# A change to a kernel

A Trainium2 kernel in raw Bass. Each change is traced through the code before it is run; then its result is given, and at the end why.

## The inputs

From the reference program:

~~~python
D_MODEL = 1024
BATCH = 1
SEQ = 1024
DEPTH = 1
GDN_HEADS = 4
GDN_DK = 128
GDN_DV = 128
GDN_CONV = 4
GDN_CHUNK = 64
HG_HEADS = 4
HG_DF = 128
HG_DI = 128
HG_CHUNK = 16
N_BRANCH = 2
NORM_EPS = 1e-6
GDN_QK = GDN_HEADS * GDN_DK
GDN_V = GDN_HEADS * GDN_DV
HG_F = HG_HEADS * HG_DF
HG_I = HG_HEADS * HG_DI
SPLIT_SIZES = [2 * GDN_QK + GDN_V,
               GDN_HEADS,
               GDN_HEADS,
               GDN_V,
               HG_F,
               HG_F,
               HG_I,
               HG_I,
               N_BRANCH * D_MODEL]
IN_COLS = sum(SPLIT_SIZES)
SPLIT_IDX = [int(v) for v in np.cumsum(SPLIT_SIZES)[:-1]]
kernel_name = "hybrid_gdn_hgrn2_gated_merge"
_drawn_inputs = setup_inputs
def setup_inputs(seed: int = 0) -> dict:
    key = jax.random.key(seed)
    ks = jax.random.split(key, 12)
    f32 = jnp.float32
    x = jax.random.normal(ks[0], (BATCH, SEQ, D_MODEL), f32)
    norm_w = 1.0 + 0.02 * jax.random.normal(ks[1], (DEPTH, D_MODEL), f32)
    w_in = jax.random.normal(ks[2], (DEPTH, D_MODEL, IN_COLS), f32) * D_MODEL ** -0.5
    conv_w = jax.random.normal(ks[3], (DEPTH, GDN_CONV, 2 * GDN_QK + GDN_V), f32) * GDN_CONV ** -0.5
    a_log = jnp.log(jax.random.uniform(ks[4], (DEPTH, GDN_HEADS), f32, 1.0, 16.0))
    dt = jnp.exp(jax.random.uniform(ks[5], (DEPTH, GDN_HEADS), f32, np.log(1e-3), np.log(1e-1)))
    dt_bias = dt + jnp.log(-jnp.expm1(-dt))
    gdn_norm_w = 1.0 + 0.02 * jax.random.normal(ks[6], (DEPTH, GDN_DV), f32)
    hg_lb_logits = 0.1 * jax.random.normal(ks[7], (DEPTH, HG_F), f32)
    hg_norm_w = 1.0 + 0.02 * jax.random.normal(ks[8], (DEPTH, HG_DI), f32)
    w_branch = jax.random.normal(ks[9], (DEPTH, N_BRANCH, GDN_V, D_MODEL), f32) * GDN_V ** -0.5
    w_out = jax.random.normal(ks[10], (DEPTH, D_MODEL, D_MODEL), f32) * D_MODEL ** -0.5
    final_norm_w = 1.0 + 0.02 * jax.random.normal(ks[11], (D_MODEL,), f32)
    return {"x": x, "norm_w": norm_w, "w_in": w_in, "conv_w": conv_w, "a_log": a_log,
            "dt_bias": dt_bias, "gdn_norm_w": gdn_norm_w, "hg_lb_logits": hg_lb_logits,
            "hg_norm_w": hg_norm_w, "w_branch": w_branch, "w_out": w_out,
            "final_norm_w": final_norm_w}
def setup_inputs(seed=0):
    import zlib
    import numpy as np
    out = dict(_drawn_inputs(seed))
    spreads = {}
    factors = {'norm_w': 3.095, 'gdn_norm_w': 8.0, 'hg_norm_w': 8.0, 'final_norm_w': 2.827}
    for name, (base, spread) in spreads.items():
        noise = np.random.default_rng([zlib.crc32(name.encode()), seed]).standard_normal(out[name].shape)
        drawn = base * np.exp(spread * noise) if base else spread * noise
        out[name] = __import__('jax').numpy.asarray(drawn.astype(out[name].dtype))
    for name, factor in factors.items():
        out[name] = (out[name] * factor).astype(out[name].dtype)
    return out
~~~

## The kernel

This version passes the check below. Parts that the changes do not touch are left out, as marked.

~~~python
from contextlib import ExitStack
import concourse.bass as bass
from concourse import mybir
F32 = mybir.dt.float32
F32R = mybir.dt.float32r
I32 = mybir.dt.int32
ALU = mybir.AluOpType
ACT = mybir.ActivationFunctionType
P = 128
TOK = 1024
DM = 1024
NT = TOK // P
KS = DM // P
H = 4
HALF = 512
EPS = 1e-6
LV = 7
QSCALE = float(P) ** -0.5
MM = 3 * KS
S_AB, S_QKV, S_HQF, S_HI, S_ZA, S_ZB, S_MERGE = 0, 1, 13, 21, 25, 29, 33
S_OUT = S_MERGE + 3 * KS
# ... lines 22 to 30 left out
ALL_GROUPS = first_group(S_OUT)
def bass_hybrid_gdn_hgrn2(nc, xT, xtok, w_tiles, params, fnorm, consts, out):
    with ExitStack() as ctx:
# ... lines 34 to 36 left out
            def sb(name, shape, dt=F32):
                size = 4
                for n in shape[1:]:
                    size *= n
                t = place(name, shape, dt, top[0])
                top[0] += (size + 31) // 32 * 32
                return t
# ... lines 44 to 47 left out
        sb = stack(top)
        xhi = sb("xhi", [P, KS, TOK], F32R)
        xlo = sb("xlo", [P, KS, TOK], F32R)
# ... lines 51 to 57 left out
        ones = sb("ones", [P, P])
        prm = sb("prm", [P, 64])
        gb_col = sb("gb_col", [P, NT, 2, H])
        col = sb("col", [P, 64])
        ident, tri, pair_mask = cst[:, 0:P], cst[:, P:2 * P], cst[:, 2 * P:3 * P]
        inv_mask = cst[:, 3 * P:3 * P + (LV - 1) * 64].rearrange("p (l n) -> p l n", n=64)
        hg_mask = cst[:, 3 * P + (LV - 1) * 64:].rearrange("p (l n) -> p l n", n=64)
        nw, cw = prm[:, 0:KS], prm[:, 8:56].rearrange("p (c j) -> p c j", j=4)
        gnw, hnw, lbl = prm[:, 56:57], prm[:, 57:58], prm[:, 58:62]
        alog, dtb = prm[0:H, 62:63], prm[0:H, 63:64]
        eps, one = col[:, 0:1], col[:, 1:2]
        nega = col[0:H, 2:3]
        lb, omlb, lbe = col[:, 4:8], col[:, 8:12], col[:, 16:20]
        gcs, gle, kdc = col[:, 12:16], col[:, 16:20], col[:, 20:24]
# ... lines 72 to 74 left out
        X = place("X", [P, 9, 3 * HALF], F32, arena)
        xraw = place("xraw", [P, KS, TOK], F32, arena)
        work = arena + 56 * 1024
        w1 = [work]
# ... lines 79 to 84 stand in the diff
        ab1 = sb("ab1", [H, TOK])
        ab2 = sb("ab2", [H, TOK])
# ... lines 87 to 99 stand in the diff
        vnew = sb("vnew", [P, H, P])
        S = sb("S", [P, H, P])
        U = [sb(f"U{i}", [P, H, P]) for i in range(1, LV)]
        w3 = [work]
        sb = stack(w3)
# ... lines 105 to 111 stand in the diff
        FF = [sb(f"FF{i}", [P, H, P]) for i in range(2)]
        TOT = sb("TOT", [P, H * P])
        HA = sb("HA", [P, H, P])
        kdt = sb("kdt", [P, H, P])
        HS = sb("HS", [P, H, P])
# ... lines 117 to 122 left out
        merged = [place(f"merged{d}", [P, TOK], F32, mat[d]) for d in range(KS)]
# ... lines 124 to 131 left out
        B = [ctx.enter_context(nc.psum_tensor(f"bank{i}", [P, HALF], F32)) for i in range(8)]
# ... lines 133 to 136 left out
        x_sq, x_hi, x_lo, sq_added = sem("x_sq"), sem("x_hi"), sem("x_lo"), sem("sq_added")
# ... lines 138 to 140 left out
        acc_out = [sem("acc_out0"), sem("acc_out1")]
# ... lines 142 to 144 left out
        tap_done, conv_done, silu_done = sem("tap_done"), sem("conv_done"), sem("silu_done")
        ab_row, ab_act, gb_row, gb_turned = sem("ab_row"), sem("ab_act"), sem("gb_row"), sem("gb_turned")
        sq_done, ssq_done, rs_done, qk_norm = sem("sq_done"), sem("ssq_done"), sem("rs_done"), sem("qk_norm")
        gcum_done, gcs_out, dif_done, kv_turned, att_done = (
            sem("gcum_done"), sem("gcs_out"), sem("dif_done"), sem("kv_turned"), sem("att_done"))
        dec_done, egr_done, kdc_done, v_out = sem("dec_done"), sem("egr_done"), sem("kdc_done"), sem("v_out")
# ... lines 151 to 155 left out
        kd_ready = sem("kd_ready")
        ks_done, x0_done, tx_done, vn_done = sem("ks_done"), sem("x0_done"), sem("tx_done"), sem("vn_done")
        o_done, su_done, s_ready, oa_out = sem("o_done"), sem("su_done"), sem("s_ready"), sem("oa_out")
        hi_turned, hi_out = sem("hi_turned"), sem("hi_out")
        o_sq, o_ss, o_rs, o_nrm = sem("o_sq"), sem("o_ss"), sem("o_rs"), sem("o_nrm")
# ... lines 161 to 168 left out
        m_hi, m_lo = sem("m_hi"), sem("m_lo")
        out_done, h_res, h_rs, h_out = sem("out_done"), sem("h_res"), sem("h_rs"), sem("h_out")
# ... lines 171 to 187 left out
        def totals(lv, t, g=None):
# ... lines 189 to 205 left out
        def leave(eng):
            eng.drain().then_inc(phase, 1)
        def enter(eng, n):
            eng.wait_ge(phase, 4 * n)
# ... lines 210 to 244 left out
        def _(pe):
            def gemm(s, n0=0, n1=2 * MM):
                for n in range(n0, n1):
                    half, m = divmod(n, MM)
                    k, term = divmod(m, 3)
                    g = first_group(s) + half
                    if n == 0:
                        pe.wait_ge(w_hi, s + 1)
                        pe.wait_ge(w_lo, s + 1)
                    if m == 0 and s > S_QKV:
                        pe.wait_ge(acc_out[g % 2], g // 2)
                    w = wlo if term == 2 else whi
                    x = xlo if term == 1 else xhi
                    mm = nc.tensor.matmul(B[g % 2][:], w[s % RING][:, k, :], x[:, k, HALF * half:HALF * (half + 1)],
                                          start=(m == 0), stop=(m == MM - 1))
                    if m == MM - 1:
                        mm.then_inc(acc_done, 1)
            def square_sums(src, banks):
# ... lines 263 to 268 stand in the diff
            for k in range(KS):
                pe.wait_ge(x_hi, k + 1)
# ... lines 271 to 281 left out
            for half in range(2):
                pe.wait_ge(sq_added, KS - 1 + half)
                nc.tensor.matmul(B[2 + half][:], ones[:], sqa[:, HALF * half:HALF * (half + 1)],
                                 start=True, stop=True).then_inc(ss_done, 1)
            gemm(S_QKV, 12)
# ... lines 287 to 292 stand in the diff
                    for t in range(NT):
                        mm = nc.tensor.transpose(B[4][:, 64 * t:64 * (t + 1)], gb[:, P * t:P * (t + 1)],
                                                 ident[0:64, 0:64])
                    mm.then_inc(gb_turned, 1)
            leave(pe)
            fed = [0] * NT
            def fill(t, n, upto=2 * MM):
# ... lines 300 to 322 stand in the diff
                for h in range(H):
                    mm = nc.tensor.matmul(B[3][:, P * h:P * (h + 1)], TT[:, h, :], X0[:, P * h:P * (h + 1)],
                                          start=True, stop=True)
                mm.then_inc(tx_done, 1)
            def outputs(t):
                pe.wait_ge(vn_done, t + 1)
                if t < NT - 1:
                    pe.wait_ge(egr_done, t + 2)
# ... lines 331 to 335 left out
                mm.then_inc(o_done, 1)
                for h in range(H):
# ... lines 338 to 348 stand in the diff
                if t:
                    new_values(t - 1)
                pe.wait_ge(qk_norm, t + 1)
                for h in range(H):
                    both = X[:, t + 1, 0:2 * HALF].rearrange("p (g h n) -> p g h n", g=2, h=H)[:, :, h, :]
                    mm = nc.tensor.matmul(B[6 + h // 2][:, 256 * (h % 2):256 * (h % 2 + 1)],
                                          qkv(t)[:, H + h, :], both, start=True, stop=True)
                mm.then_inc(att_done, 1)
                pe.wait_ge(dif_done, t + 1)
                for i, b in ((1, 2), (2, 4)):
                    for h in range(H):
                        mm = nc.tensor.transpose(B[b][:, P * h:P * (h + 1)], qkv(t)[:, H * i + h, :], ident)
                mm.then_inc(kv_turned, 1)
                fill(t, 3)
# ... lines 363 to 371 left out
                for lv in range(1, LV):
# ... lines 373 to 413 left out
                    if lv == 4:
                        pe.wait_ge(kg_done, 2 * (t + 1))
                        pe.wait_ge(s_ready, t + 1)
                        if last:
                            pe.wait_ge(kd_ready, t + 1)
                        else:
                            pe.wait_ge(rs_done, 2 * (t + 2))
# ... lines 421 to 424 left out
                fill(t, 2 * MM, upto)
            fill(NT - 1, 2)
            new_values(NT - 1)
            fill(NT - 1, 6)
# ... lines 429 to 441 stand in the diff
                    if turn_hi:
# ... lines 443 to 454 left out
            for t in range(NT):
                fed = [MM * (t % 2) + (12 if t == 0 else 0)]
                def fill(n):
                    n = min(n, MM * (t % 2 + 1) - fed[0])
                    gemm(S_ZA + t // 2, fed[0], fed[0] + n)
                    fed[0] += n
# ... lines 461 to 503 left out
                mm.then_inc(hs_done, 1)
# ... lines 505 to 515 stand in the diff
                gemm(S_MERGE + 3 * d + 1)
                s = S_MERGE + 3 * d + 2
# ... lines 518 to 522 left out
                for half in range(2):
                    part = slice(HALF * half, HALF * (half + 1))
                    for br in range(2):
                        g = first_group(s) + 2 * half + br
                        pe.wait_ge(acc_out[g % 2], g // 2)
# ... lines 528 to 535 left out
            def out_product(t, k, e, last):
                hi, lo = wout(k)
                for term in range(3):
                    m = xlo if term == 1 else xhi
                    w = lo if term == 2 else hi
                    mm = nc.tensor.matmul(B[t][:], m[:, k, P * t:P * (t + 1)], w[:, HALF * e:HALF * (e + 1)],
# ... lines 542 to 558 stand in the diff
            if s < S_OUT + RING:
                return whi[s % RING][:], wlo[s % RING][:]
            k = s - S_OUT
            cut = "p (k n) -> p k n"
            return wohi[:, k, :].rearrange(cut, k=KS), wolo[:, k, :].rearrange(cut, k=KS)
        def split_waits(eng, s):
            eng.wait_ge(s_w[s % 2], 16 * (s // 2 + 1))
            if s >= S_OUT + RING:
                eng.wait_ge(acc_done, ALL_GROUPS)
# ... lines 568 to 570 left out
        def _(act):
            def link(ins, n=[0]):
                n[0] += 1
                ins.then_inc(astep, 1)
                act.wait_ge(astep, n[0])
            def split_hi(s):
                split_waits(act, s)
                nc.scalar.activation(split_target(s)[0], wraw[s % 2][:], ACT.Identity).then_inc(w_hi, 1)
# ... lines 579 to 582 left out
            for k in range(KS):
                act.wait_ge(s_x[k], 16)
                nc.scalar.activation(xhi[:, k, :], xraw[:, k, :], ACT.Identity, scale=nw[:, k:k + 1]).then_inc(x_hi, 1)
                if k >= 2:
                    act.wait_ge(sq_added, k - 1)
                nc.scalar.activation(sqx[k % 2][:], xraw[:, k, :], ACT.Square).then_inc(x_sq, 1)
            split_hi(1)
            for half in range(2):
                act.wait_ge(ss_done, half + 1)
                part = rms[:, HALF * half:HALF * (half + 1)]
                link(nc.scalar.activation(part, B[2 + half][:], ACT.Ln, bias=eps, scale=1.0 / DM))
                nc.scalar.activation(part, part, ACT.Exp, scale=-0.5).then_inc(rms_done, 1)
# ... lines 595 to 605 stand in the diff
                c = s - S_QKV
                dst = X[:, 4 * half + 1:4 * half + 5, P * c:P * (c + 1)]
                nc.scalar.activation(dst, conv[half][:].rearrange("p (t n) -> p t n", n=P),
                                     ACT.Silu).then_inc(silu_done, 1)
            for u in range(2 * (S_HQF - S_QKV)):
                c, half = divmod(u, 2)
                out_of_bank(act, 2 * S_QKV + u)
                if u >= 2:
# ... lines 614 to 650 stand in the diff
                    nc.scalar.activation(vtok[:], B[4][:], ACT.Identity).then_inc(v_out, 1)
                if t:
                    act.wait_ge(o_done, t)
                    nc.scalar.activation(X[:, t - 1, 2 * HALF:3 * HALF], B[5][:], ACT.Identity).then_inc(oa_out, 1)
# ... lines 655 to 659 left out
                for lv in range(1, LV - 1 if t < NT else 1):
# ... lines 661 to 663 left out
                    if lv == 1 and t < NT - 1:
                        norm(t + 1, 0)
                    if lv == 3:
                        split_hi(S_HQF + t + 2)
                    if lv == 4 and t < NT - 1:
# ... lines 669 to 688 stand in the diff
                    hi_copy(u - 1)
            hi_copy(NT - 1)
            leave(act)
            enter(act, 3)
# ... lines 693 to 695 left out
            def forget(t):
# ... lines 697 to 699 left out
                nc.scalar.activation(KR[t % 2][:], tile, ACT.Sigmoid, scale=-1.0).then_inc(hf_sig, 1)
                nc.scalar.activation(FF[t % 2][:], tile, ACT.Sigmoid).then_inc(hf_sig, 1)
            forget(0)
            for t in range(NT):
# ... lines 704 to 712 left out
                nc.scalar.activation(X[:, 0:4, P * t:P * (t + 1)], B[6][:].rearrange("p (h n) -> p h n", n=P),
                                     ACT.Identity).then_inc(ob_out, 1)
# ... lines 715 to 726 stand in the diff
                nc.scalar.activation(yhi[0][:, h, :].rearrange("p (t n) -> p t n", n=P),
                                     X[:, 0:NT, 2 * HALF + P * h:2 * HALF + P * (h + 1)], ACT.Identity).then_inc(y_hi, 1)
            act.wait_ge(y_lo, H)
            for h in range(H):
                nc.scalar.activation(yhi[1][:, h, :], X[:, h, 0:TOK], ACT.Identity).then_inc(y_hi, 1)
            for d in range(KS):
                for r in range(2):
                    for half in range(2):
# ... lines 735 to 751 stand in the diff
                act.wait_ge(h_res, NT + t + 1)
                link(nc.scalar.activation(scr[:], hres[t][:], ACT.Square, accum_out=ssh[:, t, 0:1]))
                link(nc.scalar.activation(rh[:, t:t + 1], ssh[:, t, 0:1], ACT.Ln, bias=eps, scale=1.0 / DM))
                nc.scalar.activation(rh[:, t:t + 1], rh[:, t:t + 1], ACT.Exp, scale=-0.5).then_inc(h_rs, 1)
        @block.gpsimd
        def _(pool):
            def split_lo(s):
                split_waits(pool, s)
                pool.wait_ge(w_hi, s + 1)
                hi, lo = split_target(s)
                nc.gpsimd.tensor_tensor(lo, wraw[s % 2][:], hi.bitcast(F32), ALU.subtract).then_inc(w_lo, 1)
            nc.gpsimd.memset(ones[:], 1.0)
            nc.gpsimd.memset(one, 1.0)
            nc.gpsimd.memset(eps, EPS).then_inc(setup, 1)
            for s in range(S_HQF + 2):
# ... lines 767 to 780 stand in the diff
                for i in (1, 0):
                    part = X[:, t + 1, HALF * i:HALF * (i + 1)]
                    nc.gpsimd.tensor_tensor(part, part, egr[t % 2][:].rearrange("p h n -> p (h n)"),
                                            ALU.mult).then_inc(kg_done, 1)
# ... lines 785 to 813 left out
            for t in range(NT):
                pool.wait_ge(hf_f, t + 1)
                for lv in range(LV):
# ... lines 817 to 819 left out
                    for g in range(2):
                        pool.wait_ge(hl_psum, hlevel(t, lv, g))
                        k_even = blocks(KR[t % 2][:, pair(g), :], s)[:, :, 0, :]
                        nc.gpsimd.tensor_tensor(k_even, k_even,
                                                totals(lv, t, g)[:, :, 1:2].broadcast_to([P, 128 // s, s]),
                                                ALU.mult).then_inc(k_upd, 1)
                    if lv == 2 and t < NT - 1:
                        complement(t + 1)
                if t % 2:
                    split_lo(S_ZA + t // 2 + 2)
                if t:
                    z_apply(t - 1)
# ... lines 832 to 841 stand in the diff
                split_lo(s)
        @block.vector
        def _(dve):
            V = nc.vector
            steps = [0]
            def link(ins):
                steps[0] += 1
                ins.then_inc(dstep, 1)
                dve.wait_ge(dstep, steps[0])
            def take(g, dst, rows_=P):
                dve.wait_ge(acc_done, g + 1)
                half = g % 2
                r = rms[0:rows_, HALF * half:HALF * (half + 1)]
                b = B[half + (4 if g < 2 else 0)][0:rows_, :]
                if len(dst.shape) == 3:
                    r, b = (a.rearrange("p (t n) -> p t n", n=P) for a in (r, b))
                V.tensor_tensor(dst, b, r, ALU.mult).then_inc(acc_out[half], 1)
# ... lines 859 to 879 left out
            def decays(n):
                if n == 0:
                    dve.wait_ge(acc_out[0], 1)
                    dve.wait_ge(acc_out[1], 1)
                    V.tensor_scalar(ab1[:], ab[0:H, :], dtb, 0.0, ALU.add, ALU.max)
                    link(V.tensor_scalar(ab2[:], ab[0:H, :], dtb, None, ALU.add))
                    link(V.tensor_scalar(gb[0:H, :], ab2[:], -1.0, None, ALU.mult))
                    V.tensor_tensor(ab2[:], ab2[:], gb[0:H, :], ALU.min).then_inc(ab_row, 1)
                elif n == 1:
                    dve.wait_ge(ab_act, 1)
                    link(V.tensor_scalar(nega, nega, -1.0, None, ALU.mult))
                    dve.wait_ge(ab_act, 3)
                    link(V.tensor_tensor(ab1[:], ab1[:], ab2[:], ALU.add))
                    V.tensor_scalar(gb[0:H, :], ab1[:], nega, None, ALU.mult).then_inc(gb_row, 1)
                elif n == 2:
                    dve.wait_ge(ab_act, 4)
                    link(V.tensor_scalar(ab[32:32 + H, :], ab[32:32 + H, :], 1.0, None, ALU.add))
                    V.reciprocal(gb[32:32 + H, :], ab[32:32 + H, :]).then_inc(gb_row, 1)
                elif n == 3:
                    link(V.reciprocal(lb, lbe))
                    link(V.tensor_tensor(lbe, lbe, lb, ALU.mult))
                    link(V.tensor_tensor(lb, lbe, lbe, ALU.subtract))
                    V.tensor_scalar(omlb, lb, -1.0, 1.0, ALU.mult, ALU.add)
                elif n == 8:
# ... lines 904 to 927 stand in the diff
                V.scalar_tensor_tensor(out=q, in0=q, scalar=QSCALE, in1=sq[:, 0, :], op0=ALU.mult,
                                       op1=ALU.mult).then_inc(qk_norm, 1)
            def norm_k(t):
                dve.wait_ge(rs_done, 2 * t + 1)
                k = X[:, t + 1, HALF:2 * HALF]
                V.tensor_tensor(k, k, sq[:, 1, :], ALU.mult)
            def differences(t, heads, last):
                dve.wait_ge(gcum_done, t + 1)
                if not last:
                    V.tensor_copy(gcs, B[3][:, 0:H]).then_inc(gcs_out, 1)
                    dve.wait_ge(gcs_out, t + 1)
                for h in heads:
                    V.tensor_scalar(dec[t % 2][:, h, :], B[5][:, P * h:P * (h + 1)], gcs[:, h:h + 1], 0.0,
                                    ALU.subtract, ALU.min)
# ... lines 942 to 947 stand in the diff
                                ALU.mult).then_inc(vn_done, 1)
            def new_state(t):
                dve.wait_ge(su_done, t + 1)
                for h in range(H):
# ... lines 952 to 961 stand in the diff
                dve.wait_ge(att_done, t + 1)
                dve.wait_ge(decm_done, t + 1)
                for h in range(H):
                    ins = V.scalar_tensor_tensor(out=AT[:, h, :],
# ... lines 966 to 970 left out
                V.tensor_tensor(TT[:], TT[:], ident[:, None, :].broadcast_to([P, H, P]), ALU.add).then_inc(tt_first, 1)
                if t:
                    dve.wait_ge(o_done, t)
                for i in range(2):
                    ins = V.tensor_tensor(QK[:, 2 * i:2 * i + 2, :],
                                          B[6 + i][:].rearrange("p (h n) -> p h n", n=2 * P)[:, :, 0:P],
                                          dec[t % 2][:, 2 * i:2 * i + 2, :], ALU.mult)
                ins.then_inc(qk_ready, 1)
# ... lines 979 to 981 left out
                dve.wait_ge(kdc_done, t + 1)
                V.tensor_tensor(kdec[:], B[2][:].rearrange("p (h n) -> p h n", n=P), by_head(kdc),
# ... lines 984 to 989 stand in the diff
                                        B[6 + g][:, 0:128].rearrange("p (h b s) -> p h b s", h=2, s=s),
                                        mask(inv_mask[:, lv - 1, :], s), ALU.mult).then_inc(u_ready, 1)
                    for g in range(2):
# ... lines 993 to 997 left out
                        V.tensor_tensor(part, packed(B[6 + g][:, 128:256], s), part, ALU.add).then_inc(t_ready, 1)
# ... lines 999 to 1008 left out
                    if lv == 5:
                        dve.wait_ge(ks_done, t + 1)
                        dve.wait_ge(v_out, t + 1)
                        V.tensor_tensor(X0[:], vtok[:], B[2][:], ALU.subtract).then_inc(x0_done, 1)
# ... lines 1013 to 1019 left out
            for u in range(NT):
                if u >= 2:
                    dve.wait_ge(hi_turned, u - 1)
# ... lines 1023 to 1029 stand in the diff
            def take_z(u):
                if u >= 2:
                    dve.wait_ge(z_y, u - 1)
                take(2 * S_ZA + u, zr[u % 2][:])
            def forget(t, part):
                f = FF[t % 2]
                if part == 0:
                    dve.wait_ge(hf_sig, 2 * (t + 1))
                    V.tensor_tensor(f[:], f[:], by_head(omlb), ALU.mult).then_inc(hf_f0, 1)
                elif part == 1:
                    dve.wait_ge(hf_f0, t + 1)
                    V.tensor_tensor(f[:], f[:], by_head(lb), ALU.add).then_inc(hf_f, 1)
                else:
# ... lines 1043 to 1045 left out
                    V.tensor_tensor(QP[t % 2][:], X[:, 0:H, P * t:P * (t + 1)], f[:], ALU.mult).then_inc(qf_done, 1)
            def new_hstate(t):
                dve.wait_ge(hs_done, t + 1)
                for h in range(H):
                    ins = V.scalar_tensor_tensor(out=HS[:, h, :], in0=HS[:, h, :], scalar=TOT[:, 504 + h:505 + h],
# ... lines 1051 to 1089 left out
            take_z(NT - 1)
            leave(dve)
# ... lines 1092 to 1101 stand in the diff
                dve.wait_ge(y_hi, H * br + h + 1)
                if br:
                    y, cut = X[:, h, 0:TOK], "p n -> p n"
                    hi, lo = yhi[br][:, h, :], ylo[br][:, h, :]
                else:
# ... lines 1107 to 1112 stand in the diff
            for h in range(H):
# ... lines 1114 to 1120 left out
            for d in range(KS):
                for r in range(2):
                    for half in range(2):
                        if d:
                            dve.wait_ge(m_done, 2 * d)
                        if d or r:
# ... lines 1127 to 1137 stand in the diff
                        g = first_group(S_MERGE + 3 * d + 2) + 2 * half + br
                        dve.wait_ge(acc_done, g + 1)
                        V.tensor_tensor(gate[:, part], B[g % 2][:], gate[:, part], ALU.mult).then_inc(acc_out[g % 2], 1)
# ... lines 1141 to 1154 stand in the diff
                        if t == 0:
                            dve.wait_ge(s_fn, 16)
                        dve.wait_ge(h_rs, t + 1)
                        V.scalar_tensor_tensor(out=hres[t][:], in0=hres[t][:], scalar=rh[:, t:t + 1], in1=fnw[:],
                                               op0=ALU.mult, op1=ALU.mult).then_inc(h_out, 1)
# ... lines 1160 to 1163 left out
    for lv in range(LV):
# ... lines 1165 to 1211 left out
~~~

## The check

Each version is built for the chip and then run in the instruction-level simulator with its race detector on. The run must end, and the outputs must be finite and agree with the reference within bounds. A version can fail by a data race, a semaphore race, a deadlock, NaN or inf, wrong values, a read of memory that it has not written, or a refusal by the build. The simulator fills memory that was never written with NaN and refuses most reads of bytes that still belong to an earlier tile.

## Change 1, to the kernel above

~~~diff
--- before.py
+++ after.py
@@ -79,6 +79,7 @@
         sb = stack(w1)
         pre = sb("pre", [P, 3 + TOK])
         conv = [sb(f"conv{i}", [P, HALF]) for i in range(2)]
+        qkv_end = w1[0]
         sqx = [sb(f"sqx{i}", [P, TOK]) for i in range(2)]
         sqa = sb("sqa", [P, TOK])
         ab = sb("ab", [64, TOK])
@@ -87,13 +88,14 @@
         gb = sb("gb", [64, TOK])
         w2 = [work]
         sb = stack(w2)
-        sq = sb("sq", [P, 2, HALF])
-        dec = [sb(f"dec{i}", [P, H, P]) for i in range(2)]
-        egr = [sb(f"egr{i}", [P, H, P]) for i in range(2)]
         kdec = sb("kdec", [P, H, P])
         vtok = sb("vtok", [P, HALF])
         AT = sb("AT", [P, H, P])
         QK = sb("QK", [P, H, P])
+        w2[0] = max(w2[0], qkv_end)
+        sq = sb("sq", [P, 2, HALF])
+        dec = [sb(f"dec{i}", [P, H, P]) for i in range(2)]
+        egr = [sb(f"egr{i}", [P, H, P]) for i in range(2)]
         T = sb("T", [P, H, P])
         TT = sb("TT", [P, H, P])
         X0 = sb("X0", [P, HALF])
@@ -105,7 +107,7 @@
         hitok = sb("hitok", [P, NT, H, P])
         w3b = [w3[0]]
         hst = [sb(f"hst{i}", [P, HALF]) for i in range(2)]
-        nrm = sb("nrm", [P, HALF])
+        nrm = [sb(f"nrm{i}", [P, HALF]) for i in range(4)]
         sb = stack(w3b)
         QP = [sb(f"QP{i}", [P, H, P]) for i in range(2)]
         KR = [sb(f"KR{i}", [P, H, P]) for i in range(2)]
@@ -263,6 +265,25 @@
                 for i, b in enumerate(banks):
                     mm = nc.tensor.matmul(B[b][:], ones[:], src[:, i, :], start=True, stop=True)
                 return mm
+            def norm_sums(t):
+                pe.wait_ge(sq_done, t + 1)
+                if t:
+                    pe.wait_ge(kd_ready, t)
+                    pe.wait_ge(v_out, t)
+                else:
+                    pe.wait_ge(gb_turned, 2)
+                nc.tensor.matmul(B[4][:], ones[:], sq[:, 1, :], start=True, stop=True).then_inc(ssq_done, 1)
+                nc.tensor.matmul(B[2][:], ones[:], sq[:, 0, :], start=True, stop=True).then_inc(ssq_done, 1)
+            def decay_sums(t):
+                if t:
+                    pe.wait_ge(s_ready, t)
+                if t >= 2:
+                    pe.wait_ge(oa_out, t - 1)
+                nc.tensor.matmul(B[3][:, 0:H], tri, gb_col[:, t, 0, :], start=True, stop=True)
+                for h in range(H):
+                    mm = nc.tensor.matmul(B[5][:, P * h:P * (h + 1)],
+                                          gb_col[:, t, 0, h:h + 1].broadcast_to([P, P]), tri, start=True, stop=True)
+                mm.then_inc(gcum_done, 1)
             pe.wait_ge(setup, 1)
             pe.wait_ge(w_hi, 1)
             pe.wait_ge(w_lo, 1)
@@ -287,6 +308,9 @@
             for s in range(S_QKV + 1, S_HQF):
                 for half in range(2):
                     gemm(s, MM * half, MM * (half + 1))
+                    if s == S_QKV + 2 * H + 2 and half == 0:
+                        norm_sums(0)
+                        decay_sums(0)
                 if s == 4:
                     pe.wait_ge(gb_row, 2)
                     pe.wait_ge(s_cst, 16)
@@ -300,23 +324,6 @@
                 n = min(n, upto - fed[t])
                 gemm(S_HQF + t, fed[t], fed[t] + n)
                 fed[t] += n
-            def norm_sums(t):
-                pe.wait_ge(sq_done, t + 1)
-                if t:
-                    pe.wait_ge(kd_ready, t)
-                    pe.wait_ge(v_out, t)
-                nc.tensor.matmul(B[4][:], ones[:], sq[:, 1, :], start=True, stop=True).then_inc(ssq_done, 1)
-                nc.tensor.matmul(B[2][:], ones[:], sq[:, 0, :], start=True, stop=True).then_inc(ssq_done, 1)
-            def decay_sums(t):
-                if t:
-                    pe.wait_ge(s_ready, t)
-                if t >= 2:
-                    pe.wait_ge(oa_out, t - 1)
-                nc.tensor.matmul(B[3][:, 0:H], tri, gb_col[:, t, 0, :], start=True, stop=True)
-                for h in range(H):
-                    mm = nc.tensor.matmul(B[5][:, P * h:P * (h + 1)],
-                                          gb_col[:, t, 0, h:h + 1].broadcast_to([P, P]), tri, start=True, stop=True)
-                mm.then_inc(gcum_done, 1)
             def new_values(t):
                 pe.wait_ge(x0_done, t + 1)
                 pe.wait_ge(t_ready, level(t, LV - 1, 1))
@@ -338,11 +345,7 @@
                     mm = nc.tensor.matmul(B[3][:, P * h:P * (h + 1)], kdec[:, h, :], vnew[:, h, :],
                                           start=True, stop=True)
                 mm.then_inc(su_done, 1)
-            fill(0, 10)
-            norm_sums(0)
-            pe.wait_ge(gb_turned, 2)
-            decay_sums(0)
-            fill(0, 10)
+            fill(0, 6)
             for t in range(NT):
                 last = t == NT - 1
                 upto = 2 * MM - (14 if last else 0)
@@ -429,13 +432,13 @@
             outputs(NT - 1)
             fill(NT - 1, 2 * MM)
             leave(pe)
+            def output_squares(n):
+                pe.wait_ge(o_sq, n + 1)
+                nc.tensor.matmul(B[4 + n % 4][:], ones[:], nrm[n % 4][:], start=True, stop=True).then_inc(o_ss, 1)
             for u in range(NT):
-                gemm(S_HI + u // 2, MM * (u % 2), MM * (u % 2) + 12)
-                pe.wait_ge(o_sq, u + 1)
-                if u:
-                    pe.wait_ge(o_nrm, u)
-                nc.tensor.matmul(B[3][:], ones[:], nrm[:], start=True, stop=True).then_inc(o_ss, 1)
-                gemm(S_HI + u // 2, MM * (u % 2) + 12, MM * (u % 2) + 24)
+                gemm(S_HI + u // 2, MM * (u % 2), MM * (u % 2) + 20)
+                output_squares(u)
+                gemm(S_HI + u // 2, MM * (u % 2) + 20, MM * (u % 2) + 24)
                 if u >= 1:
                     turn_hi = u - 1
                     out_of_bank(pe, 2 * S_HI + turn_hi)
@@ -505,11 +508,12 @@
                 fill(24)
             leave(pe)
             for u in range(NT):
-                gemm(S_ZB + u // 2, MM * (u % 2), MM * (u % 2) + 12)
-                pe.wait_ge(o_sq, NT + u + 1)
-                pe.wait_ge(o_nrm, NT + u)
-                nc.tensor.matmul(B[3][:], ones[:], nrm[:], start=True, stop=True).then_inc(o_ss, 1)
-                gemm(S_ZB + u // 2, MM * (u % 2) + 12, MM * (u % 2) + 24)
+                gemm(S_ZB + u // 2, MM * (u % 2), MM * (u % 2) + 20)
+                if u < 4:
+                    output_squares(NT + 2 * u)
+                gemm(S_ZB + u // 2, MM * (u % 2) + 20, MM * (u % 2) + 24)
+                if u < 4:
+                    output_squares(NT + 2 * u + 1)
             leave(pe)
             for d in range(KS):
                 gemm(S_MERGE + 3 * d)
@@ -542,17 +546,17 @@
                                           start=(k == 0 and term == 0), stop=(k == KS - 1 and term == 2))
                 if last:
                     mm.then_inc(out_done, 1)
-            pe.wait_ge(acc_out[0], ALL_GROUPS // 2)
-            pe.wait_ge(acc_out[1], ALL_GROUPS // 2)
             for k in range(KS):
                 pe.wait_ge(m_hi, k + 1)
                 pe.wait_ge(m_lo, k + 1)
                 pe.wait_ge(w_hi, S_OUT + k + 1)
                 pe.wait_ge(w_lo, S_OUT + k + 1)
-                for t in range(NT):
+                for t in (*range(2, NT), 0, 1):
+                    if k == 0 and t < 2:
+                        pe.wait_ge(acc_out[t], ALL_GROUPS // 2)
                     out_product(t, k, 0, k == KS - 1)
             for t in range(NT):
-                pe.wait_ge(h_res, t + 1)
+                pe.wait_ge(h_res, (t - 2) % NT + 1)
                 for k in range(KS):
                     out_product(t, k, 1, k == KS - 1)
         def split_target(s):
@@ -595,11 +599,21 @@
             nc.scalar.activation(nega, alog, ACT.Exp).then_inc(ab_act, 1)
             act.wait_ge(ab_row, 1)
             nc.scalar.activation(lbe, lbe, ACT.Exp).then_inc(ab_act, 1)
-            act.wait_ge(ab_row, 2)
-            link(nc.scalar.activation(ab2[:], ab2[:], ACT.Exp))
-            nc.scalar.activation(ab2[:], ab2[:], ACT.Ln, bias=one[0:H]).then_inc(ab_act, 1)
-            nc.scalar.activation(ab[32:32 + H, :], ab[32:32 + H, :], ACT.Exp, scale=-1.0).then_inc(ab_act, 1)
             split_hi(2)
+            def squares(t):
+                if t:
+                    act.wait_ge(qk_norm, t)
+                nc.scalar.activation(sq[:].rearrange("p g n -> p (g n)"), X[:, t + 1, 0:2 * HALF],
+                                     ACT.Square).then_inc(sq_done, 1)
+            def norm(t, i):
+                act.wait_ge(ssq_done, 2 * (t + 1) - i)
+                link(nc.scalar.activation(sq[:, i, :], B[2 + 2 * i][:], ACT.Ln, bias=eps))
+                nc.scalar.activation(sq[:, i, :], sq[:, i, :], ACT.Exp, scale=-0.5).then_inc(rs_done, 1)
+            def decays(t):
+                act.wait_ge(dif_done, t + 1)
+                nc.scalar.activation(dec[t % 2][:], dec[t % 2][:], ACT.Exp).then_inc(dec_done, 1)
+                nc.scalar.activation(egr[t % 2][:].rearrange("p h n -> p (h n)"), B[5][:], ACT.Exp).then_inc(egr_done, 1)
+                nc.scalar.activation(kdc, gle, ACT.Exp).then_inc(kdc_done, 1)
             def silu(u):
                 s, half = S_QKV + u // 2, u % 2
                 act.wait_ge(conv_done, u + 1)
@@ -614,37 +628,33 @@
                     act.wait_ge(silu_done, u - 1)
                 nc.scalar.activation(conv[half][:], pre[:, HALF * half:HALF * (half + 1)], ACT.Identity,
                                      scale=cw[:, c, 0:1]).then_inc(tap_done, 1)
+                if u == 1:
+                    act.wait_ge(ab_row, 2)
+                    link(nc.scalar.activation(ab2[:], ab2[:], ACT.Exp))
+                    nc.scalar.activation(ab2[:], ab2[:], ACT.Ln, bias=one[0:H]).then_inc(ab_act, 1)
+                    nc.scalar.activation(ab[32:32 + H, :], ab[32:32 + H, :], ACT.Exp, scale=-1.0).then_inc(ab_act, 1)
                 if u:
                     silu(u - 1)
                 if half:
                     split_hi(S_QKV + c + 2)
+                if u == 2 * H * 2 + 3:
+                    act.wait_ge(silu_done, 2 * H * 2)
+                    act.wait_ge(sq_added, KS)
+                    squares(0)
+                elif u == 2 * H * 2 + 4:
+                    norm(0, 1)
+                    norm(0, 0)
+                elif u == 2 * H * 2 + 6:
+                    decays(0)
             silu(2 * (S_HQF - S_QKV) - 1)
             leave(act)
             enter(act, 1)
             nc.scalar.preload_act_table_set("natural_log_exp_and_others")
-            def squares(t):
-                if t:
-                    act.wait_ge(qk_norm, t)
-                nc.scalar.activation(sq[:].rearrange("p g n -> p (g n)"), X[:, t + 1, 0:2 * HALF],
-                                     ACT.Square).then_inc(sq_done, 1)
-            def norm(t, i):
-                act.wait_ge(ssq_done, 2 * (t + 1) - i)
-                link(nc.scalar.activation(sq[:, i, :], B[2 + 2 * i][:], ACT.Ln, bias=eps))
-                nc.scalar.activation(sq[:, i, :], sq[:, i, :], ACT.Exp, scale=-0.5).then_inc(rs_done, 1)
             def turned_t(t, lv):
                 for g in range(2):
                     act.wait_ge(tt_psum, turned(t, lv, g))
                     nc.scalar.activation(TT[:, pair(g), :].rearrange("p h n -> p (h n)"), B[3 + g][:, 0:256],
                                          ACT.Identity).then_inc(tt_ready, 1)
-            def decays(t):
-                act.wait_ge(dif_done, t + 1)
-                nc.scalar.activation(dec[t % 2][:], dec[t % 2][:], ACT.Exp).then_inc(dec_done, 1)
-                nc.scalar.activation(egr[t % 2][:].rearrange("p h n -> p (h n)"), B[5][:], ACT.Exp).then_inc(egr_done, 1)
-                nc.scalar.activation(kdc, gle, ACT.Exp).then_inc(kdc_done, 1)
-            squares(0)
-            norm(0, 1)
-            norm(0, 0)
-            decays(0)
             for t in range(NT + 1):
                 if t < NT:
                     act.wait_ge(kv_turned, t + 1)
@@ -669,20 +679,28 @@
                         decays(t + 1)
             leave(act)
             enter(act, 2)
-            def out_squares(u, src):
-                if u:
-                    act.wait_ge(o_nrm, u)
-                nc.scalar.activation(nrm[:].rearrange("p (a b) -> p a b", b=P), src, ACT.Square).then_inc(o_sq, 1)
-                act.wait_ge(o_ss, u + 1)
-                link(nc.scalar.activation(nrm[:], B[3][:], ACT.Ln, bias=eps, scale=1.0 / P))
-                nc.scalar.activation(nrm[:], nrm[:], ACT.Exp, scale=-0.5).then_inc(o_rs, 1)
+            def out_squares(n):
+                if n >= 4:
+                    act.wait_ge(o_nrm, n - 3)
+                u = n - NT
+                src = X[:, n, 2 * HALF:3 * HALF] if n < NT else X[:, u // 2, HALF * (u % 2):HALF * (u % 2 + 1)]
+                nc.scalar.activation(nrm[n % 4][:], src, ACT.Square).then_inc(o_sq, 1)
+            def out_rms(n):
+                act.wait_ge(o_ss, n + 1)
+                r = nrm[n % 4][:]
+                link(nc.scalar.activation(r, B[4 + n % 4][:], ACT.Ln, bias=eps, scale=1.0 / P))
+                nc.scalar.activation(r, r, ACT.Exp, scale=-0.5).then_inc(o_rs, 1)
             def hi_copy(u):
                 act.wait_ge(hi_turned, u + 1)
                 c, half = divmod(u, 2)
                 nc.scalar.activation(hitok[:, 4 * half:4 * half + 4, c, :],
                                      B[2][:].rearrange("p (t n) -> p t n", n=P), ACT.Identity).then_inc(hi_out, 1)
+            for n in range(2):
+                out_squares(n)
             for u in range(NT):
-                out_squares(u, X[:, u, 2 * HALF:3 * HALF].rearrange("p (a b) -> p a b", b=P))
+                out_rms(u)
+                if u + 2 < NT:
+                    out_squares(u + 2)
                 if u % 2:
                     split_hi(S_HI + u // 2 + 2)
                 if u:
@@ -715,12 +733,19 @@
             z_gate(NT - 1)
             leave(act)
             enter(act, 4)
+            nc.scalar.preload_act_table_set("natural_log_exp_and_others")
+            for n in range(2):
+                out_squares(NT + n)
+            for n in range(NT):
+                out_rms(NT + n)
+                if n + 2 < NT:
+                    out_squares(NT + n + 2)
+                if n % 4 == 3:
+                    split_hi(S_ZB + n // 4 + 2)
             for u in range(NT):
-                nc.scalar.preload_act_table_set("natural_log_exp_and_others")
-                out_squares(NT + u, X[:, u // 2, HALF * (u % 2):HALF * (u % 2 + 1)].rearrange("p (a b) -> p a b", b=P))
-                if u % 2:
-                    split_hi(S_ZB + u // 2 + 2)
                 z_gate(NT + u)
+                if u in (3, 5):
+                    split_hi(S_ZB + u // 2 + 3)
             leave(act)
             enter(act, 5)
             for h in range(H):
@@ -735,17 +760,16 @@
                         out_of_bank(act, first_group(S_MERGE + 3 * d + r) + half)
                         buf = (gateb if r else merged[d])[:, HALF * half:HALF * (half + 1)]
                         nc.scalar.activation(buf, buf, ACT.Sigmoid).then_inc(g_sig, 1)
-                    if d < KS - 1 or r == 0:
-                        split_hi(S_MERGE + 3 * d + r + 2)
+                    split_hi(S_MERGE + 3 * d + r + 2)
                 if d < KS - 1:
                     split_hi(S_MERGE + 3 * d + 4)
             act.wait_ge(acc_done, first_group(S_OUT - 1))
             for k in range(KS):
                 act.wait_ge(m_done, 2 * (k + 1))
                 nc.scalar.activation(xhi[:, k, :], merged[k][:], ACT.Identity).then_inc(m_hi, 1)
-                if k == KS - 2:
-                    split_hi(S_OUT)
-            for k in range(1, KS):
+                if k == 3:
+                    split_hi(S_OUT + 1)
+            for k in range(2, KS):
                 split_hi(S_OUT + k)
             nc.scalar.preload_act_table_set("natural_log_exp_and_others")
             for t in range(NT):
@@ -767,14 +791,14 @@
                 split_lo(s)
             leave(pool)
             enter(pool, 1)
-            for u in U:
-                nc.gpsimd.memset(u[:], 0.0)
-            nc.gpsimd.memset(S[:], 0.0).then_inc(s_ready, 1)
             def mask_decays(t):
                 pool.wait_ge(dec_done, t + 1)
                 nc.gpsimd.tensor_tensor(dec[t % 2][:], dec[t % 2][:], tri[:, None, :].broadcast_to([P, H, P]),
                                         ALU.mult).then_inc(decm_done, 1)
             mask_decays(0)
+            for u in U:
+                nc.gpsimd.memset(u[:], 0.0)
+            nc.gpsimd.memset(S[:], 0.0).then_inc(s_ready, 1)
             for t in range(NT):
                 pool.wait_ge(egr_done, t + 1)
                 pool.wait_ge(kv_turned, t + 1)
@@ -832,10 +856,12 @@
             z_apply(NT - 1)
             leave(pool)
             enter(pool, 4)
+            split_lo(S_ZB + 2)
+            split_lo(S_ZB + 3)
             for u in range(NT):
-                if u % 2:
-                    split_lo(S_ZB + u // 2 + 2)
                 z_apply(NT + u)
+                if u in (3, 5):
+                    split_lo(S_ZB + u // 2 + 3)
             leave(pool)
             enter(pool, 5)
             for s in range(S_MERGE + 2, NS):
@@ -904,24 +930,6 @@
                     dve.wait_ge(gb_turned, 1)
                     V.tensor_copy(gb_col[:], B[4][:].rearrange("p (t e n) -> p t e n", t=NT, n=32)[:, :, :, 0:H]
                                   ).then_inc(gb_turned, 1)
-            decays(0)
-            for u in range(2 * (S_HQF - S_QKV)):
-                c, half = divmod(u, 2)
-                if u:
-                    dve.wait_ge(conv_done, u)
-                take(2 * S_QKV + u, pre[:, 3 + HALF * half:3 + HALF * (half + 1)])
-                dve.wait_ge(tap_done, u + 1)
-                for j in range(1, 4):
-                    ins = V.scalar_tensor_tensor(out=conv[half][:], in0=pre[:, HALF * half + j:HALF * (half + 1) + j],
-                                                 scalar=cw[:, c, j:j + 1], in1=conv[half][:], op0=ALU.mult,
-                                                 op1=ALU.add)
-                    if j < 3:
-                        link(ins)
-                ins.then_inc(conv_done, 1)
-                if u:
-                    decays(u)
-            leave(dve)
-            enter(dve, 1)
             def norm_q(t):
                 dve.wait_ge(rs_done, 2 * t + 2)
                 q = X[:, t + 1, 0:HALF]
@@ -942,6 +950,29 @@
                 if last:
                     V.tensor_tensor(gle, B[5][:].rearrange("p (h n) -> p h n", n=P)[:, :, P - 1], gcs,
                                     ALU.subtract).then_inc(dif_done, 1)
+            for u in range(2 * (S_HQF - S_QKV)):
+                c, half = divmod(u, 2)
+                if u:
+                    dve.wait_ge(conv_done, u)
+                take(2 * S_QKV + u, pre[:, 3 + HALF * half:3 + HALF * (half + 1)])
+                dve.wait_ge(tap_done, u + 1)
+                for j in range(1, 4):
+                    ins = V.scalar_tensor_tensor(out=conv[half][:], in0=pre[:, HALF * half + j:HALF * (half + 1) + j],
+                                                 scalar=cw[:, c, j:j + 1], in1=conv[half][:], op0=ALU.mult,
+                                                 op1=ALU.add)
+                    if j < 3:
+                        link(ins)
+                ins.then_inc(conv_done, 1)
+                if u:
+                    decays(u - 1)
+                if u == 2 * H * 2 + 5:
+                    norm_k(0)
+                    norm_q(0)
+                    differences(0, (0, 1), False)
+                elif u == 2 * H * 2 + 6:
+                    differences(0, (2, 3), True)
+            leave(dve)
+            enter(dve, 1)
             def new_values(t):
                 dve.wait_ge(tx_done, t + 1)
                 V.tensor_tensor(vnew[:], B[3][:].rearrange("p (h n) -> p h n", n=P), by_head(gb_col[:, t, 1, :]),
@@ -952,10 +983,6 @@
                     ins = V.scalar_tensor_tensor(out=S[:, h, :], in0=S[:, h, :], scalar=egr[t % 2][:, h, P - 1:P],
                                                  in1=B[3][:, P * h:P * (h + 1)], op0=ALU.mult, op1=ALU.add)
                 ins.then_inc(s_ready, 1)
-            norm_k(0)
-            norm_q(0)
-            differences(0, (0, 1), False)
-            differences(0, (2, 3), True)
             for t in range(NT):
                 if t:
                     new_values(t - 1)
@@ -984,6 +1011,8 @@
                                 ALU.mult).then_inc(kd_ready, 1)
                 for lv in range(1, LV):
                     s = 1 << lv
+                    if t == 0 and lv == 1:
+                        dve.wait_ge(s_ready, 1)
                     for g in range(2):
                         dve.wait_ge(u_psum, level(t, lv, g))
                         V.tensor_tensor(even_odd(U[lv - 1][:, pair(g), :], s)[:, :, :, 0, :],
@@ -1023,7 +1052,7 @@
                 take(2 * S_HI + u, hst[u % 2][:])
                 dve.wait_ge(o_rs, u + 1)
                 o = X[:, u, 2 * HALF:3 * HALF]
-                V.scalar_tensor_tensor(out=o, in0=o, scalar=gnw, in1=nrm[:], op0=ALU.mult,
+                V.scalar_tensor_tensor(out=o, in0=o, scalar=gnw, in1=nrm[u % 4][:], op0=ALU.mult,
                                        op1=ALU.mult).then_inc(o_nrm, 1)
             leave(dve)
             enter(dve, 3)
@@ -1092,10 +1121,11 @@
             enter(dve, 4)
             for u in range(NT):
                 take_z(NT + u)
-                dve.wait_ge(o_rs, NT + u + 1)
-                o = X[:, u // 2, HALF * (u % 2):HALF * (u % 2 + 1)]
-                V.scalar_tensor_tensor(out=o, in0=o, scalar=hnw, in1=nrm[:], op0=ALU.mult,
-                                       op1=ALU.mult).then_inc(o_nrm, 1)
+                for n in range(2 * u, min(2 * u + 2, NT)):
+                    dve.wait_ge(o_rs, NT + n + 1)
+                    o = X[:, n // 2, HALF * (n % 2):HALF * (n % 2 + 1)]
+                    V.scalar_tensor_tensor(out=o, in0=o, scalar=hnw, in1=nrm[n % 4][:], op0=ALU.mult,
+                                           op1=ALU.mult).then_inc(o_nrm, 1)
             leave(dve)
             enter(dve, 5)
             def split_y(br, h):
@@ -1107,6 +1137,11 @@
                     y = X[:, 0:NT, 2 * HALF + P * h:2 * HALF + P * (h + 1)]
                     hi, lo = (a[:, h, :].rearrange("p (t n) -> p t n", n=P) for a in (yhi[br], ylo[br]))
                 V.tensor_tensor(lo, y, hi.bitcast(F32), ALU.subtract).then_inc(y_lo, 1)
+            def split_merged(ks):
+                for k in ks:
+                    dve.wait_ge(m_hi, k + 1)
+                    V.tensor_tensor(xlo[:, k, :], merged[k][:], xhi[:, k, :].bitcast(F32),
+                                    ALU.subtract).then_inc(m_lo, 1)
             def take_gate(d, r, half):
                 take(first_group(S_MERGE + 3 * d + r) + half,
                      (gateb if r else merged[d])[:, HALF * half:HALF * (half + 1)])
@@ -1127,11 +1162,9 @@
                             take_gate(d, r, half)
                 if d == KS - 1:
                     dve.wait_ge(acc_done, first_group(S_OUT - 1))
-                    for k in range(KS - 1):
-                        dve.wait_ge(m_hi, k + 1)
-                        V.tensor_tensor(xlo[:, k, :], merged[k][:], xhi[:, k, :].bitcast(F32),
-                                        ALU.subtract).then_inc(m_lo, 1)
                 for half in range(2):
+                    if d == KS - 1:
+                        split_merged(range(3 * half, 3 * half + 3 - half))
                     part = slice(HALF * half, HALF * (half + 1))
                     dve.wait_ge(g_sig, 4 * (d + 1))
                     for br, gate in ((0, merged[d]), (1, gateb)):
@@ -1141,14 +1174,12 @@
                         out_of_bank(dve, g)
                     V.tensor_tensor(merged[d][:, part], merged[d][:, part], gateb[:, part],
                                     ALU.add).then_inc(m_done, 1)
-            dve.wait_ge(m_hi, KS)
-            V.tensor_tensor(xlo[:, KS - 1, :], merged[KS - 1][:], xhi[:, KS - 1, :].bitcast(F32),
-                            ALU.subtract).then_inc(m_lo, 1)
+            split_merged(range(5, KS))
             for e in range(2):
-                for t in range(NT):
+                for i, t in enumerate(range(NT) if e else (*range(2, NT), 0, 1)):
                     if e == 0:
                         dve.wait_ge(s_res[t], 16)
-                    dve.wait_ge(out_done, NT * e + t + 1)
+                    dve.wait_ge(out_done, NT * e + i + 1)
                     part = hres[t][:, HALF * e:HALF * (e + 1)]
                     V.tensor_tensor(part, B[t][:], part, ALU.add).then_inc(h_res, 1)
                     if e:
~~~

### Trace

1. The hunks in order.
- Layout: `qkv_end` is taken after `conv`. `kdec, vtok, AT, QK` move first, then `sq, dec, egr` from `max(w2[0], qkv_end)`. `nrm` becomes four buffers.
- PE: `norm_sums(0)` and `decay_sums(0)` move into the QKV loop at s = 11, half 0 (banks 2 to 5; `sq_done, ssq_done, gcum_done`). Before the t loop only `fill(0, 6)` remains. `output_squares` uses banks 4 to 7. The output product begins at t = 2.
- ACT: the `ab_row, 2` work moves to u = 1. `squares(0)`, `norm(0, i)` and `decays(0)` move to u = 19, 20 and 22. `out_squares` and `out_rms` are pipelined by two. Weight splits move.
- Pool: memsets follow `mask_decays(0)`; the ZB splits are reordered.
- DVE: `decays(u - 1)`; the first norm and `differences` run at u = 21 and 22; a wait on `s_ready` is added; the norm applies come two a trip; `split_merged` and the output order change.

2. Layout by bytes from `work`: does the early `sq/dec/egr` hit live data? `pre` is 1027 * 4 = 4108, rounded to 4128, and `conv` adds 4096, so `qkv_end` = 8224. The four moved tiles end at 8192. `sq` takes 8224 to 12320 (sqx0), `dec` to 16416 (sqx1), `egr` to 20512 (sqa); `ab` starts there. ACT executes `act.wait_ge(sq_added, KS)` before writing `sq`, and PE waits for `sq_added` of 8 at its second half, so 8 is the full count. `sqa` is read by the PE sums, and ACT has waited `ss_done` of 2. DVE's `dec` write follows `rs_done`, which follows that same ACT wait. These overlaps are closed.

3. Do banks 2 to 5 serve the early sums? `norm_sums(0)` waits `sq_done` 1, issued after ACT's linked reads of B2 and B3, and `gb_turned` 2, raised by DVE's copy out of B4. That copy follows DVE's waits on `acc_out[0]` and `acc_out[1]`, covering takes 0 and 1 from B4 and B5. Free.

4. Is there a cycle around u = 19 to 22? ACT at 19 needs DVE take 19, whose gemm PE has issued. `squares(0)` then raises `sq_done`. PE passes s = 11 half 0 and posts `ssq_done` 2 and `gcum_done` 1. ACT at 20 posts `rs_done` 2. DVE at 21 does `norm_k`, `norm_q` and heads 0, 1; at 22 it gets tap 23 from ACT, which has not yet reached `decays(0)`, and posts `dif_done` 1. ACT then proceeds. No cycle.

5. Does `squares(0)` read finished data? X slot 1 for q and k is c = 0 to 7, half 0, so u = 0, 2, ..., 14. ACT waits `silu_done` of 2 * H * 2 = 16, which covers silu 0 to 15. `lbe` and `gle` share columns 16 to 19 of `col`; `lbe` is last read in `decays(3)` at u = 4 on DVE, under `link` waits, long before `gle` at u = 22.

6. `decays(u - 1)`: `ab_row` 2 is posted at DVE u = 1, and ACT waits for it after its tap for u = 1, so both advance. `ab_act` 3 and 4 then feed DVE u = 2 and 3. PE's `gb_row` 2 comes after s = 4, and DVE copies at u = 9.

7. Now the removed PE block: which waits went with it? PE has `leave(pe)` after the QKV loop and no printed `enter`. Formerly its first `norm_sums(0)` waited `sq_done` 1, raised by ACT only after `enter(act, 1)`. That made PE wait for every engine's phase 1, all silus included. Now `sq_done` 1 comes at ACT u = 19. What does PE still wait for before it reads v of t = 0?

8. PE's sequence after the QKV loop: `fill(0, 6)` runs `gemm(S_HQF, 0, 6)`. It waits `w_hi` 14, posted by `split_hi(S_QKV + c + 2)` with c = 10, at ACT u = 21; `w_lo` 14, whose Pool split needs that same `w_hi`; and `acc_out[0]` of 26 // 2 = 13, DVE's take at u = 22. In the t = 0 trip, `qk_norm` 1 comes from DVE u = 21 and `dif_done` 1 from DVE u = 22. Then, with nothing between:
`for i, b in ((1, 2), (2, 4)):` and `mm = nc.tensor.transpose(B[b][:, P * h:P * (h + 1)], qkv(t)[:, H * i + h, :], ident)`.
For i = 2, h = 3 this reads column block c = 11 of t = 0, in X slot 1 (columns 1408 to 1535).

9. Who writes those bytes? `dst = X[:, 4 * half + 1:4 * half + 5, P * c:P * (c + 1)]` with c = 11, half 0 is silu(22). ACT issues it as `silu(u - 1)` at u = 23. At u = 22 ACT is held in `decays(0)` by `act.wait_ge(dif_done, t + 1)`, the same increment that releases PE. After it ACT still runs two Exps over 512 columns, the small Exp for `kdc` and tap 23, and only then silu(22). PE has at most four k transposes and the first three v transposes before its read.

10. Could an indirect edge order them? Every semaphore in step 8 is raised before silu(22) is issued. Silu(22) raises only `silu_done`, which PE does not wait on in this stretch. The later `v_out` edge is on the consumer side of the transposes. The Trainium skill's architecture page says engines run in parallel and synchronise only through semaphores, so nothing orders the PE read and the ACT write. The slot holds old `xraw` bytes (offset 11776, within the 32 KiB), so the read is of stale bytes, and the access is unordered.

11. The remaining places, briefly. The moved memsets: DVE's `s_ready` 1 wait precedes its U writes. Norm pipeline: `out_squares(n)` waits `o_nrm` n - 3, freeing `nrm[n % 4]`; bank 4 + n % 4 is reused after `out_rms(n - 4)`, which ACT issued, with its linked Ln, before `o_sq` n + 1. ZB: `out_squares(15)` needs `o_nrm` 12, given by DVE trips 0 and 1, before `z_y` 9 is needed in trip 2; no cycle. Output: t = 0, 1 come last, with `acc_out[t]` waits, and `(t - 2) % NT + 1` matches DVE's rotated order.

12. Weighing: the only fault found is the v transpose of head 3, t = 0, against silu(22). It does not depend on a rare schedule, since no edge exists and PE is released earlier than ACT. Wrong values would follow from it, but the race detector meets the unordered pair first. The forecast is a data race on X.

Verdict before the run: it fails with a data race (chance of passing: 4 in 100).

### Result

The version failed with a data race.

~~~text
RaceCondition: Single-core race (core 0)
WRITE(X_65) without proper synchronization with prior op READ(X_65) which is PE instruction #659, but this WRITE is only synchronized with PE instructions through #641.
Prior Instruction I-1114 :  PE Matmult out=[dt.float32@bank4_set+384:[[512, 128], [1, 128]]] in=[dt.float32@cst_60_set:[[1216, 128], [1, 128]], dt.float32@X_65_set+2944:[[13824, 128], [1, 128]]] start_tensor_calc=True stop_tensor_calc=True is_transpose=True tile_size=(128, 128) tile_position=(0, 0)  update:S[kv_turned]++1
Current Instruction I-6150 : ACT Activation wait:S[conv_done]>=23 out=[dt.float32@X_65_set+2944:[[13824, 128], [1536, 4], [1, 128]]] in=[dt.float32@conv0_68_set:[[512, 128], [1, 512]], 0, 1, 0] func=ActivationFunctionType.Silu  update:S[silu_done]++1
~~~

## Trying a fix

Steps 7 to 10 found this: `X_65` offset 2944 is step 8's slot 1, column 1408, read by PE instruction #659 into `bank4` +384; the ACT write waiting `conv_done` 23 is `silu(22)`. PE needs `silu_done` 23 before the first v transposes; later trips follow `v_out`.

~~~diff
--- before.py
+++ after.py
@@ -359,4 +359,6 @@
                 mm.then_inc(att_done, 1)
                 pe.wait_ge(dif_done, t + 1)
+                if t == 0:
+                    pe.wait_ge(silu_done, 2 * (S_HQF - S_QKV) - 1)
                 for i, b in ((1, 2), (2, 4)):
                     for h in range(H):
~~~

The count is 2 * 12 - 1 = 23, reached by `silu(22)`, so all four v blocks of the first half precede the reads. `silu(22)` needs only `conv_done` 23 and earlier ACT work, fed by gemms PE has already issued, so no cycle appears. `silu(23)` writes the other half, and its increment follows the counted ones. The remaining risk is a later ordering in the output phases, hidden until now. Chance of passing: 85 in 100.

The patched version passed the check.

The run confirms that this version passes the simulator's check; it was not run on a chip. The patch cures the fault: 23 counts exactly through `silu(22)`. It gives up one overlap, since the wait stands before the loop, so at t = 0 the four k transposes and the v transposes of heads 0 to 2 wait too, though only the v block of head 3 lacked an order. The early norm and decay work stays where change 1 put it.

## Why change 1 failed

The deciding rule is from the Trainium skill's architecture page: engines run in parallel and are ordered only through semaphores. Before change 1, PE's first `norm_sums(0)` waited for an increment that ACT raised only after `enter(act, 1)`, hence after all 24 silus. The moved wait no longer implies that.

On a chip PE could transpose the stale `xraw` bytes held there; not run.

The trace in hindsight. The forecast before the run was right, and for the reported pair. Steps 7 to 10 decided it. Recounted: `w_hi` 14 at u = 21, `acc_out[0]` 13 at u = 22, offset 2944 * 4 = 11776; all hold.

A false phrase stands in step 12: "PE is released earlier than ACT". Both wait for `dif_done` 1, as step 9 says; after it ACT has the three Exps of `decays(0)` and tap 23 to issue before `silu(22)`, and PE, once past its own wait, has seven transposes before its read. Step 10 also says too much in "Every semaphore in step 8 is raised before silu(22) is issued": Pool raises `w_lo` 14, and nothing orders that before `silu(22)`. What holds is that no semaphore of step 8 needs `silu(22)`. For the same reason "at most" in step 9 is too strong: PE may still stand at `w_lo` 14 in `fill(0, 6)` when `dif_done` 1 is raised.

The patched version's pass supports the closures of steps 4 and 11 in the simulator only. It showed no second fault. Step 8 rests on the definition of `qkv`, which is left out; element 2944 in the message confirms its reading.

To carry over. When work is hoisted across a phase boundary, list what the moved wait used to imply transitively. Then check each later read on that engine against the last writer of those bytes, and each later write against their earlier readers and writers.
